# A change to a kernel

A Trainium2 kernel in raw Bass. Each change is traced through the code before it is run; then its result is given, and at the end why.

## The inputs

From the reference program:

~~~python
D_MODEL = 1024
BATCH = 1
SEQ = 512
DEPTH = 1
CHUNK = 64
POOL_WIDTH = D_MODEL // 2
POOL_GROUPS = 4
POOL_GROUP_DIM = POOL_WIDTH // POOL_GROUPS
POOL_WINDOWS = (2, 4, 8, 16)
CONV_WIDTH = D_MODEL // 2
CONV_K = 31
D_FF = 4 * D_MODEL
IN_COLS = POOL_WIDTH + 2 * CONV_WIDTH + 2 * D_MODEL
EPS = 1e-6
NSA_HEADS = 8
NSA_KV_GROUPS = 2
NSA_HPG = NSA_HEADS // NSA_KV_GROUPS
NSA_HEAD_DIM = 64
N_NSA_BRANCH = 3
CMP_LEN = 32
CMP_STRIDE = 16
CMP_HIDDEN = 128
SLC_LEN = 64
SLC_TOPK = 16
WINDOW = 512
Q_BLOCK = 128
FORCE_SCORE = 1.0e4
GLA_HEADS = 4
GLA_DK = 64
GLA_DV = 128
GLA_GATE_RANK = 16
GLA_GATE_TAU = 16.0
GLA_CHUNK = 64
ROPE_THETA = 500000.0
ROPE_DIM = NSA_HEAD_DIM // 4
D_FF_2 = (8 * D_MODEL + 3 * 256 - 1) // (3 * 256) * 256
NEG_INF = -1e30
NSA_Q_COLS = NSA_HEADS * NSA_HEAD_DIM
NSA_KV_COLS = N_NSA_BRANCH * 2 * NSA_KV_GROUPS * NSA_HEAD_DIM
NSA_GATE_COLS = NSA_HEADS * N_NSA_BRANCH
GLA_QK_COLS = GLA_HEADS * GLA_DK
GLA_V_COLS = GLA_HEADS * GLA_DV
def setup_inputs(seed=0):
    out = dict(first_inputs(seed))
    for name, value in second_inputs(seed + 1).items():
        if name != "x":
            out[name + "_2"] = value
    return out
def setup_inputs(seed=0):
    import zlib
    import numpy as np
    out = dict(_drawn_inputs(seed))
    spreads = {}
    factors = {'conv_b': 2.851,
     'conv_ln_b': 5.95,
     'norm_mix_2': 6.48,
     'cmp_pe_k_2': 8.0,
     'cmp_pe_v_2': 38.038,
     'cmp_k_w1_2': 3.97,
     'cmp_k_w2_2': 4.038,
     'gla_gate_b_2': 5.708,
     'gla_norm_2': 8.0,
     'norm_ffn_2': 17.057}
    for name, (base, spread) in spreads.items():
        noise = np.random.default_rng([zlib.crc32(name.encode()), seed]).standard_normal(out[name].shape)
        drawn = base * np.exp(spread * noise) if base else spread * noise
        out[name] = jnp.asarray(drawn.astype(out[name].dtype))
    for name, factor in factors.items():
        out[name] = (out[name] * factor).astype(out[name].dtype)
    return out
~~~

## The kernel

This version passes the check below. Parts that the changes do not touch are left out, as marked.

~~~python
import itertools
import numpy as np
import concourse.bass as bass
from concourse import mybir
from contextlib import ExitStack
P = 128
T = 512
D = 1024
KT = D // P
TT = T // P
POOL_G = 4
CONV_K = 31
# ... lines 13 to 36 left out
        self.sem, self.n, self.extra = sem, 0, 0
# ... lines 38 to 40 left out
    def wait(self, eng, back=0):
# ... lines 42 to 52 left out
    half = 8
# ... lines 54 to 56 left out
    for base in (0, HD):
# ... lines 58 to 75 left out
def build(nc, a, out):
    f32, f32r, bf16 = mybir.dt.float32, mybir.dt.float32r, mybir.dt.bfloat16
    ALU, ACT, AX = mybir.AluOpType, mybir.ActivationFunctionType, mybir.AxisListType
    ADD, SUB, MUL, MAX = ALU.add, ALU.subtract, ALU.mult, ALU.max
    def at(name, shape, dt, kb):
        return nc.alloc_sbuf_tensor_at(name, [P] + shape, dt, offset=16512 + int(kb * KB))
    def f(ap):
        return ap.bitcast(f32)
    XT = at("x_T", [KT, T], f32, 0)
    HHI, HLO = at("h_hi", [KT, T], f32r, 16), at("h_lo", [KT, T], f32r, 32)
# ... lines 86 to 89 left out
    CB = 96
# ... lines 91 to 94 left out
    EPSB = at("eps", [1], f32, CB + 3.25)
# ... lines 96 to 101 left out
    SB = 105
    SQ = [at(f"sq{i}", [T], f32, SB + 2 * i) for i in range(2)]
    HS = [at(f"h_now{i}", [T], f32, SB + 4 + 2 * i) for i in range(2)]
    SQA, RS, RSTD = (at(n, [T], f32, SB + 8 + 2 * j) for j, n in enumerate(("sq_sum", "root", "rstd")))
    ROOTR, RSTDR = at("root_rows", [P], f32, SB + 10), at("rstd_rows", [P], f32, SB + 10.5)
# ... lines 107 to 125 left out
    Y = at("y_T", [KT, T], f32, R1 + 66)
    HN = at("h_T", [KT, T], f32, R1 + 66)
    FHI = [at(f"f_hi{i}", [KT, T], f32r, R1 + 32 * i) for i in range(2)]
    FLO = [at(f"f_lo{i}", [KT, T], f32r, R1 + 16 + 32 * i) for i in range(2)]
# ... lines 130 to 134 left out
    UHI, ULO = at("u_hi", [KT, T], f32r, R1), at("u_lo", [KT, T], f32r, R1 + 16)
    FF = [at(f"f_now{i}", [T], f32, SB + 2 * i) for i in range(2)]
    G = [nc.alloc_psum_tensor(f"gemm{i}", [P, T], f32) for i in range(4)]
    M = [nc.alloc_psum_tensor(f"misc{i}", [P, T], f32) for i in range(4)]
    ctx = ExitStack()
    sems = {}
    def S(name):
        if name not in sems:
            sems[name] = ctx.enter_context(nc.semaphore(name))
        return sems[name]
    raw_ready = [S(f"raw_ready{i}") for i in range(RING)]
    evac = [S(f"evacuated{i}") for i in range(4)]
    PH, s_at, b_at = {}, 0, 0
    for name, n, bps in [("in", 14, 2), ("pool_out", 2, 4), ("conv_out", 2, 4), ("wo", 4, 2)] + \
            [("up0", 4, 2), ("up1", 4, 2), ("down0", 4, 2), ("up2", 4, 2), ("down1", 4, 2), ("up3", 4, 2),
             ("down2", 4, 2), ("down3", 4, 2)] + \
            [("small", 1, 1), ("gla", 6, 2), ("nsa", 5, 2), ("merge_b", 4, 2), ("merge_a", 4, 2), ("branch2", 4, 4), ("wout", 4, 2),
             ("fup0", 8, 2), ("fup1", 8, 2), ("fdown0", 4, 2), ("fup2", 6, 2), ("fdown1", 4, 2), ("fdown2", 3, 2), ("fdown_end", 1, 4)]:
        PH[name] = (s_at, n, b_at, bps)
        s_at, b_at = s_at + n, b_at + n * bps
    N_SLABS = s_at
    BLOCKS_BEFORE = []
    for s0, n, b0, bps in PH.values():
        BLOCKS_BEFORE += [b0 + j * bps for j in range(n)]
    BLOCKS_BEFORE.append(b_at)
    PIECES = [4 if PH["nsa"][0] + 3 <= s < PH["nsa"][0] + 5 else 3 if PH["branch2"][0] <= s < PH["branch2"][0] + 4 else 2
              for s in range(N_SLABS)]
    def raw_full(s):
        if s in EARLY:
            return S(f"up_raw_ready{EARLY[s]}"), 32
        return raw_ready[SLOT[s]], 16 * sum(PIECES[x] for x in range(s + 1) if x not in EARLY and SLOT[x] == SLOT[s])
    def wide(t):
        return t[:].rearrange("p k c -> p (k c)").rearrange("p (k c) -> p k c", c=2 * SLAB)
# ... lines 168 to 174 stand in the diff
    PREV = {s: RING_SLABS[r - RING] for r, s in enumerate(RING_SLABS) if r >= RING}
    def raw_of(s):
        return EARLY_RAW[EARLY[s]] if s in EARLY else RAW[SLOT[s]]
    def hi_of(s):
        return EARLY_HI[EARLY[s]] if s in EARLY else WHI[SLOT[s]]
    def lo_of(s):
        return EARLY_LO[EARLY[s]] if s in EARLY else WLO[SLOT[s]]
    def part(t, s):
        if s == PH["small"][0]:
            return t[:, :, 0:P]
        return t[:, 0:6, :] if s >= PH["fdown2"][0] else t[:]
    def col(name, j=0, h=False):
        return PV[:, ROW0[name] + j:ROW0[name] + j + 1]
# ... lines 188 to 219 left out
    OBHI, OBLO = at("ob_hi", [4, T], f32r, R1 + 40), at("ob_lo", [4, T], f32r, R1 + 48)
# ... lines 221 to 234 left out
    OAHI, OALO = at("oa_hi", [4, T], f32r, R1 + 66), at("oa_lo", [4, T], f32r, R1 + 56)
# ... lines 236 to 240 left out
    END, HALF = PH["fdown_end"][2], T // 2
# ... lines 242 to 250 left out
    PT_BANK = [(2, 2)] * (STEPS - 2) + [(2, 0)] * 2
# ... lines 252 to 256 left out
    SIDE = [slice(0, HALF), slice(HALF, T)]
    FFN_ROOT, FFN_RSTD = 5, 3
    @block.sync
    def _(sp):
# ... lines 261 to 276 left out
        def halves(s, w, k0, c0, kts=KT):
# ... lines 278 to 280 left out
        def run(name, w, k0=0, c0=0, kts=KT):
            s0, n = PH[name][0:2]
            for j in range(n):
                load(s0 + j, halves(s0 + j, w, k0, c0 + SLAB * j, kts))
# ... lines 285 to 310 left out
        s0 = PH["small"][0]
# ... lines 312 to 314 left out
        for j, c0 in enumerate((C2_QG, C2_KG, C2_VG, C2_VG + SLAB, C2_RG, C2_RG + SLAB,
                                C2_KV, C2_KV + SLAB, C2_KV + 2 * SLAB)):
# ... lines 317 to 322 left out
        s0 = PH["merge_b"][0]
# ... lines 324 to 337 left out
        s0 = PH["branch2"][0]
# ... lines 339 to 363 left out
    def _(pe):
        def gemm(s, m, kts, col0, hi, lo, ready=None):
            pe.wait_ge(evac[m % 4], m // 4 + 1)
            bank, first = G[m % 4], True
            for n, kt in enumerate(kts):
                if ready:
                    ready(n)
                for w, x in ((hi_of, hi), (hi_of, lo), (lo_of, hi)):
                    last = n == len(kts) - 1 and w is lo_of
                    mm = nc.tensor.matmul(bank[:], w(s)[:, kt, col0:col0 + P], x(n), start=first, stop=last)
                    first = False
            mm.then_inc(S("block_full"), 1)
        def slab(s, hi, lo, kts=range(KT), ready=None):
# ... lines 377 to 379 left out
        def h(t):
            return lambda n: t[:, n, :]
        def h_ready(base):
            return lambda n: pe.wait_ge(S("hlo_ready"), base + n + 1)
# ... lines 384 to 402 left out
        def run(name, hi, lo, kts=range(KT), ready=None, lo_slab=0, slabs=None, new_h=None):
            s0, n, _, _ = PH[name]
            n = slabs or n
            for s in range(s0 + lo_slab, s0 + lo_slab + n):
                if new_h and s == s0 + lo_slab:
                    first_slab(s, 2, *new_h)
                else:
                    slab(s, hi, lo, kts, ready)
        def mean_rows(src, start, stop):
            for j in range(TT):
                mm = nc.tensor.matmul(M[0][32 * j:32 * j + 32, 0:P], INV[1024][:, 0:32], src[:, j * P:(j + 1) * P], start=start, stop=stop)
            return mm
        def spread_rstd(bank, n):
            pe.wait_ge(S("rows_inverted"), n)
            for j in range(TT):
                mm = nc.tensor.matmul(bank[:, j * P:(j + 1) * P], SEL[:, j:j + 1].broadcast_to([P, P]), RSTDR[:], start=True, stop=True)
            mm.then_inc(S("rstd_spread"), 1)
# ... lines 420 to 435 left out
        nc.tensor.matmul(M[0][:], INV[D][:], DIAG[:].rearrange("p t n -> p (t n)"), start=True, stop=True).then_inc(S("mean_ready"), 1)
# ... lines 437 to 447 left out
        pe.wait_ge(S("lo_done"), s + 1)
# ... lines 449 to 455 left out
        def half_depth(name, j, hi, lo, first=0, count=4):
            s0, _, b0, _ = PH[name]
            pe.wait_ge(S("lo_done"), s0 + j + 1)
            for b in range(first, first + count):
                m = b0 + 4 * j + b
                pe.wait_ge(evac[m % 4], m // 4 + 1)
# ... lines 462 to 465 left out
                mm.then_inc(S("block_full"), 1)
# ... lines 467 to 472 left out
        half_depth("pool_out", 0, PHI, PLO, 0, 1)
        pe.wait_ge(S("ln_inverted"), 1)
        for j in range(TT):
            mm = nc.tensor.matmul(M[1][:, j * P:(j + 1) * P], SEL[:, j:j + 1].broadcast_to([P, P]), RSTDR[:], start=True, stop=True)
        mm.then_inc(S("ln_spread"), 1)
        half_depth("pool_out", 0, PHI, PLO, 1, 3)
        half_depth("pool_out", 1, PHI, PLO)
        pe.wait_ge(S("clo_ready"), CC)
        for j in range(2):
# ... lines 482 to 498 stand in the diff
            return mm
        def half_spread(half, bank):
            rows = slice(64 * half, 64 * half + 64)
            for j in range(2):
                mm = nc.tensor.matmul(bank[:, j * P:(j + 1) * P], SEL[rows, 2 * half + j:2 * half + j + 1].broadcast_to([64, P]),
                                      RSTDR[rows, :], start=True, stop=True)
            mm.then_inc(S("rstd_spread") if half else S("left_spread"), 1)
        pe.wait_ge(S("lo_done"), PH["wo"][0] + 4)
        wo_end(0, 0, 24)
        wo_end(1, 0, 24)
        wo_end(2, 0, 6)
        pe.wait_ge(S("sq_added"), KT)
        half_mean(0, SQA[:], True, False)
        pe.wait_ge(S("wo_squared"), KT)
        half_mean(0, SQ[1][:], False, True).then_inc(S("left_mean"), 1)
        wo_end(2, 6, 24)
        pe.wait_ge(S("left_inverted"), 1)
# ... lines 516 to 518 left out
        def first_up():
            s, m = PH["up0"][0], PH["up0"][2]
            pe.wait_ge(S("lo_done"), s + 2)
            for b in range(4):
                pe.wait_ge(evac[(m + b) % 4], (m + b) // 4 + 1)
            for half in range(2):
                for k in range(KT):
# ... lines 526 to 528 left out
                        pe.wait_ge(S("hhi_left"), k + 1)
                    for b in range(4):
                        for w in (hi_of, lo_of):
                            nc.tensor.matmul(G[(m + b) % 4][:, SIDE[half]], w(s + b // 2)[:, k, P * (b % 2):P * (b % 2) + P],
                                             HHI[:, k, SIDE[half]], start=half == 0 and k == 0 and w is hi_of, stop=False)
                    if half == 0 and k == 0:
                        half_mean(1, SQA[:], True, False)
                        pe.wait_ge(S("wo_squared"), KT + 1)
                        half_mean(1, SQ[0][:], False, False)
                        pe.wait_ge(S("wo_squared"), KT + 2)
# ... lines 539 to 545 stand in the diff
                mm = mean_rows(Y[:, k, :], k == 0, k == KT - 1)
            mm.then_inc(S("mean_ready"), 1)
            for b in range(4):
                if b == 1:
                    spread_rstd(M[2], 2)
                for k in range(KT):
                    pe.wait_ge(S("hlo_ready"), hlo + k + 1)
                    mm = nc.tensor.matmul(G[(m + b) % 4][:], hi_of(s + b // 2)[:, k, P * (b % 2):P * (b % 2) + P], HLO[:, k, :],
                                          start=False, stop=k == KT - 1)
                mm.then_inc(S("block_full"), 1)
        first_up()
        run("up0", h(HHI), h(HLO), lo_slab=2, slabs=2)
        for ch in range(4):
            if ch:
                run(f"up{ch}", h(HHI), h(HLO))
# ... lines 561 to 572 stand in the diff
                misc[b].wait(pe)
            misc[b].n += 1
            return M[b]
        hlo = H2
        s0, _, m0, _ = PH["small"]
        def plain(j):
            s = s0 + j
            slab(s, h(HHI), h(HLO))
        def first_in():
            blocks = [(s0, 0, m0), (s0 + 1, 0, m0 + 1), (s0 + 1, P, m0 + 2)]
# ... lines 583 to 594 stand in the diff
            mm.then_inc(S("mean_ready"), 1)
            for n, (s, c0, m) in enumerate(blocks):
                if n == 1:
                    spread_rstd(M[2], 4)
                for k in range(KT):
                    pe.wait_ge(S("u_lo_ready"), k + 1)
                    mm = nc.tensor.matmul(G[m % 4][:], hi_of(s)[:, k, c0:c0 + P], ULO[:, k, :], start=False, stop=k == KT - 1)
                mm.then_inc(S("block_full"), 1)
        first_in()
        pe.wait_ge(*evac_at(m0))
# ... lines 605 to 612 left out
        def to_tokens(src, bank, sem):
            for t in range(TT):
                mm = nc.tensor.transpose(bank[:, t * P:(t + 1) * P], src[:, t * P:(t + 1) * P], IDENT[:])
            mm.then_inc(S(sem), 1)
        def v_head(hd):
            pe.wait_ge(*evac_at(BLOCKS_BEFORE[s0 + 3] + hd))
# ... lines 619 to 666 left out
        for j in range(2):
            bank = take(2 + j)
# ... lines 669 to 692 left out
        for hd in range(GLA_H):
            pe.wait_ge(S("gla_sq_ready"), hd + 1)
            bank = take(0) if hd == 0 else bank
# ... lines 696 to 706 left out
        bank = take(2)
# ... lines 708 to 727 left out
        bank = take(0)
# ... lines 729 to 731 left out
        bank = take(1)
# ... lines 733 to 753 left out
        for t in range(TT):
            bank = take(t // 2) if t % 2 == 0 else bank
# ... lines 756 to 759 left out
        sM, _, mM, _ = PH["merge_a"]
# ... lines 761 to 793 left out
        def transpose_probs(step, g):
            t, q = step // 8, step % 4
            pe.wait_ge(S("probs_scaled"), 2 * step + g + 1)
            bank = take(PT_BANK[step][g])
# ... lines 798 to 838 left out
        s0, _, b0, _ = PH["branch2"]
        for bl in (6, 7):
            pe.wait_ge(*evac_at(mM + bl))
        for j in range(4):
            pe.wait_ge(S("lo_done"), s0 + j + 1)
            for b in range(4):
                hi, lo = ((OAHI, OALO), (OBHI, OBLO))[b % 2]
# ... lines 846 to 848 left out
        s0, _, b0, _ = PH["fup0"]
# ... lines 850 to 863 left out
        def end_block(q):
            half, b = q // 2, q % 2
            pe.wait_ge(evac[(END + q) % 4], (END + q) // 4 + 1)
            cols = slice(half * HALF, (half + 1) * HALF)
# ... lines 868 to 897 left out
        pe.wait_ge(*evac_at(END + 2))
# ... lines 899 to 906 left out
        end_mean(1, SQE[:, 1, :], False, True).then_inc(S("mean_ready"), 1)
# ... lines 908 to 914 left out
    def _(act):
        act.dma_start(SETUP[:], a["setup"].rearrange("p (n c) -> p n c", c=P)).then_inc(S("setup_loaded"), 16)
        root = Count(S("root_ready"))
        def split_hi(s):
            if s < N_SLABS:
                act.wait_ge(*raw_full(s))
                if s in PREV:
                    act.wait_ge(S("block_full"), BLOCKS_BEFORE[PREV[s] + 1])
                nc.scalar.activation(part(hi_of(s), s), part(raw_of(s), s), ACT.Copy).then_inc(S("hi_done"), SLABS_AT[s])
        def full(m, i=0, per=0):
            act.wait_ge(S("block_full"), m + 1 + i * per)
        def h_hi(base):
            for k in range(KT):
                act.wait_ge(S("hs_ready"), base + k + 1)
                nc.scalar.activation(HHI[:, k, :], HN[:, k, :], ACT.Copy).then_inc(S("hhi_ready"), 1)
        def run(name, evacuate, lo_slab=0, slabs=None):
            s0, n, b0, bps = PH[name]
            n = slabs or n
            s0, b0 = s0 + lo_slab, b0 + lo_slab * bps
# ... lines 934 to 943 stand in the diff
        act.wait_ge(S("eps_ready"), 1)
        nc.scalar.activation(TMP16[:, 0:1], EPSB[:], ACT.Sqrt)
        for t in range(TT):
            act.wait_ge(S(f"x_loaded{t}"), 16)
            if t:
                act.wait_ge(S("x_squared"), t)
            nc.scalar.activation(XSQ[:], XTOK[:, t, :], ACT.Square, accum_out=SUM4[:, t:t + 1]).then_inc(S("x_squared"), 1)
        act.wait_ge(S("x_squared"), TT)
        root.inc(nc.scalar.activation(ROOT4[:], SUM4[:], ACT.Sqrt, scale=1.0 / D, bias=EPSB[:]))
        for k in (0, 1):
            act.wait_ge(S("x_transposed"), X_ORDER.index(k) + 1)
            nc.scalar.activation(XT[:, k, :], G[k][:], ACT.Copy).then_inc(evac[k], 1)
        split_hi(0)
        h_hi(0)
        split_hi(1)
        for k, b in ((7, 2), (3, 3)):
            act.wait_ge(S("x_transposed"), X_ORDER.index(k) + 1)
            nc.scalar.activation(XT[:, k, :], G[b][:], ACT.Copy).then_inc(evac[b], 1)
        for k in (4, 5, 6):
            act.wait_ge(S("x_transposed"), X_ORDER.index(k) + 1)
            nc.scalar.activation(XT[:, k, :], X_BANKS[k][:], ACT.Copy).then_inc(S("x_upper"), 1)
        def merge_gate(j, m, i):
            full(m, i, 4)
            nc.scalar.activation(GT[:, j + (m - j - 12) + 4 * i, :], G[m % 4][:], ACT.Tanh, scale=0.5).then_inc(evac[m % 4], 1)
        for c in range(CC):
# ... lines 969 to 972 left out
            if c >= 2:
                act.wait_ge(*evac_at(m - 5))
            nc.scalar.activation(SG[c % 2][:], G[m % 4][:], ACT.Tanh, scale=0.5).then_inc(evac[m % 4], 1)
# ... lines 976 to 1006 left out
        nc.scalar.activation(ROOTR[:], M[2][:, 0:P], ACT.Sqrt, bias=EPSB[:]).then_inc(S("ln_rooted"), 1)
        for c in range(CC):
# ... lines 1009 to 1011 left out
            nc.scalar.activation(SQ[c % 2][:], CV[:, c, :], ACT.Tanh, scale=0.5).then_inc(S("ln_tanh"), 1)
            if c >= 1:
                act.wait_ge(S("silu_ready"), c)
                nc.scalar.activation(CHI[:, c - 1, :], CV[:, c - 1, :], ACT.Copy, scale=0.5).then_inc(S("chi_ready"), 1)
        act.wait_ge(S("silu_ready"), CC)
        nc.scalar.activation(CHI[:, CC - 1, :], CV[:, CC - 1, :], ACT.Copy, scale=0.5).then_inc(S("chi_ready"), 1)
        split_hi(16)
        split_hi(17)
        for k in range(KT):
            act.wait_ge(S("merged_ready"), k + 1)
            nc.scalar.activation(HHI[:, k, :], HS[k % 2][:], ACT.Copy, scale=0.5).then_inc(S("hhi_ready"), 1)
            if k == 3:
                split_hi(18)
        s0, _, b0, _ = PH["wo"]
        for k in range(KT):
            m = b0 + k
            if k % 2 == 0:
                split_hi(s0 + k // 2 + 1)
            if k == KT - 3:
                for s in (s0 + 5, s0 + 6):
                    act.wait_ge(*raw_full(s))
                    nc.scalar.activation(hi_of(s)[:], raw_of(s)[:], ACT.Copy).then_inc(S("early_hi"), 1)
            if k == KT - 2:
                nc.scalar.activation(TMP16[:, 0:1], EPSB[:], ACT.Sqrt)
            cols = SIDE[0] if k >= 6 else slice(0, T)
            full(m)
            act.wait_ge(S("sq_added"), max(k, 1))
            nc.scalar.activation(SQ[k % 2][:, cols], G[m % 4][:, cols], ACT.Square).then_inc(S("wo_squared"), 1)
            nc.scalar.activation(Y[:, k, cols], G[m % 4][:, cols], ACT.Copy).then_inc(evac[m % 4], 1)
        def root_of_rows(n, root=None):
            act.wait_ge(S("mean_ready"), n)
            if root:
# ... lines 1044 to 1053 stand in the diff
        act.wait_ge(S("left_mean"), 1)
        nc.scalar.activation(ROOTR[0:64, :], M[0][0:64, 0:P], ACT.Sqrt, bias=EPSB[0:64]).then_inc(S("left_rooted"), 1)
        wo_right(0)
        h_left(0)
        h_left(1)
        wo_right(1)
        h_left(2)
        h_left(3)
        act.wait_ge(S("mean_ready"), 2)
        nc.scalar.activation(ROOTR[64:128, :], M[0][64:128, 0:P], ACT.Sqrt, bias=EPSB[64:128]).then_inc(S("rows_rooted"), 1)
        for k in range(4, KT):
            h_left(k)
        for k in range(KT):
            act.wait_ge(S("x_ready"), k + 1)
            nc.scalar.activation(HHI[:, k, SIDE[1]], XT[:, k, SIDE[1]], ACT.Copy, scale=col("norm_mlp_pre", k)).then_inc(S("hhi_ready"), 1)
            nc.scalar.activation(Y[:, k, :], XT[:, k, :], ACT.Square).then_inc(S("x1_squared"), 1)
        root_of_rows(3)
        act.wait_ge(S("rstd_spread"), 2)
        nc.scalar.activation(RSTD[:], M[2][:], ACT.Copy).then_inc(S("mlp_rstd"), 1)
        def up_evac(ch):
            def evacuate(j, m, i):
                r = ch * KT + j + 4 * i
                act.wait_ge(*evac_at(m, i, 4))
                act.wait_ge(S("hlo_ready"), 3 * KT + r - 1)
                nc.scalar.activation(FF[j % 2][:], RL[j % 2][:], ACT.Square)
                nc.scalar.activation(FHI[ch % 2][:, j + 4 * i, :], RL[j % 2][:], ACT.Square).then_inc(S("fhi_ready"), 1)
# ... lines 1080 to 1082 left out
        def first_copy(j, m, i):
            full(m, i, 4)
            nc.scalar.activation(Y[:, j + 4 * i, :], G[m % 4][:], ACT.Copy).then_inc(evac[m % 4], 1)
        def last_square(base):
            def evacuate(j, m, i):
                act.wait_ge(*evac_at(m, i, 4))
                act.wait_ge(S("sq_added"), base + max(j, 1) + 4 * i)
                nc.scalar.activation(SQ[j % 2][:], Y[:, j + 4 * i, :], ACT.Square).then_inc(S("ysq_ready"), 1)
            return evacuate
        run("up0", up_evac(0))
        run("up1", up_evac(1))
        run("down0", first_copy)
        run("up2", up_evac(2))
# ... lines 1096 to 1113 stand in the diff
        h_hi(KT)
        s0, _, m0, _ = PH["small"]
        A_, same = nc.scalar.activation, Count(S("scalar_step"))
        def split(j):
            split_hi(s0 + j)
        def copy_out(m, dst, func=ACT.Copy, **kw):
            full(m)
            A_(dst, G[m % 4][:], func, **kw).then_inc(evac[m % 4], 1)
        split(3)
        act.wait_ge(S("gates_T"), 1)
        A_(GTH[:], M[1][:, 0:TT * 64].rearrange("p (t n) -> p t n", n=64)[:, :, 32:56], ACT.Tanh, scale=0.5).then_inc(read[1], 1)
        for j in range(2):
            act.wait_ge(read[2 + j], 1)
            same.inc(A_(SQ[j][:], QL[:, j, :], ACT.Abs))
# ... lines 1128 to 1131 left out
        for j in range(2):
            same.wait(act, 1 - j)
            A_(HS[j][:], SQ[j][:], ACT.Ln, bias=ONEB[:]).then_inc(S("softplus_ready"), 1)
        split(4)
        act.wait_ge(*evac_at(m0 + 3))
        act.wait_ge(*evac_at(m0 + 4))
# ... lines 1138 to 1140 left out
        def v_out(hd):
            act.wait_ge(S("v_T"), hd + 1)
            A_(VG[:, :, hd, :], M[hd][:].rearrange("p (c d) -> p c d", d=P), ACT.Copy).then_inc(read[hd], 1)
# ... lines 1144 to 1148 left out
        def r_out(hd):
            full(m0 + 9 + hd)
            A_(RG[:, hd, :], G[(m0 + 9 + hd) % 4][:], ACT.Tanh, scale=0.5).then_inc(S("r_tanh"), 1)
# ... lines 1152 to 1239 left out
        sM, _, mM, _ = PH["merge_a"]
# ... lines 1241 to 1282 left out
        s0 = PH["branch2"][0]
# ... lines 1284 to 1294 left out
        s0, _, b0, _ = PH["wout"]
        last = x_square(2 * KT)
# ... lines 1297 to 1308 left out
        def gate_up(name, ch):
            s0, n, b0, _ = PH[name]
# ... lines 1311 to 1326 left out
        s0, _, b0, _ = PH["fdown2"]
        last = x_square(3 * KT)
# ... lines 1329 to 1334 left out
        def end_square(q):
            act.wait_ge(*evac_at(END + q))
            cols = slice(q // 2 * HALF, (q // 2 + 1) * HALF)
# ... lines 1338 to 1355 left out
    def _(dve):
        V = nc.vector
        V.memset(EPSB[:], EPS).then_inc(S("eps_ready"), 1)
# ... lines 1359 to 1365 left out
        def split_lo(s):
            if s < N_SLABS:
                dve.wait_ge(S("hi_done"), s + 1)
                V.tensor_tensor(part(lo_of(s), s), part(raw_of(s), s), f(part(hi_of(s), s)), SUB).then_inc(S("lo_done"), SLABS_AT[s])
        def full(m, i=0, per=0):
            dve.wait_ge(S("block_full"), m + 1 + i * per)
        def residual(gain, factor):
            for k in range(KT):
                V.scalar_tensor_tensor(Y[:, k, :], Y[:, k, :], col(gain, k), factor[:], MUL, MUL).then_inc(S("y_scaled"), 1)
                if k:
                    dve.wait_ge(S("y_scaled"), scaled[0] + k)
                    V.tensor_tensor(XT[:, k - 1, :], XT[:, k - 1, :], Y[:, k - 1, :], ADD).then_inc(S("x_ready"), 1)
            dve.wait_ge(S("y_scaled"), scaled[0] + KT)
            V.tensor_tensor(XT[:, KT - 1, :], XT[:, KT - 1, :], Y[:, KT - 1, :], ADD).then_inc(S("x_ready"), 1)
            scaled[0] += KT
        scaled = [0]
        def run(name, evacuate, lo_slab=0, slabs=None):
            s0, n, b0, bps = PH[name]
            n = slabs or n
            s0, b0 = s0 + lo_slab, b0 + lo_slab * bps
# ... lines 1386 to 1395 stand in the diff
        dve.wait_ge(S("rows_transposed"), 1)
        V.tensor_copy(PV[:, 0:N_ROWS], M[0][:, 0:N_ROWS]).then_inc(S("cols_ready"), 1)
        dve.wait_ge(S("setup_loaded"), 16)
        V.tensor_copy(IDENT[:], SETUP[:, 0, :]).then_inc(S("ident_copied"), 1)
        dve.wait_ge(S("x_transposed"), 1)
        V.tensor_copy(XT[:, 2, :], G[2][:]).then_inc(S("x_first"), 1)
        dve.wait_ge(S("root_ready"), 1)
        step.inc(V.reciprocal(ROOT4[:], ROOT4[:]))
        step.wait(dve)
        V.scalar_tensor_tensor(DIAG[:], SETUP[:, 0:1, :].broadcast_to([P, TT, P]), float(D),
                               ROOT4[:].unsqueeze(2).broadcast_to([P, TT, P]), MUL, MUL).then_inc(S("diagonals_ready"), 1)
        dve.wait_ge(S("mean_ready"), 1)
        dve.wait_ge(S("cols_ready"), 1)
        dve.wait_ge(S("x_first"), 1)
        for k in range(KT):
            if k in (0, 1, 2):
                x = XT[:, k, :]
                if k < 2:
                    dve.wait_ge(evac[k], 1)
# ... lines 1415 to 1420 left out
            V.scalar_tensor_tensor(HN[:, k, :], x, col("norm_mix_pre", k), M[0][:] if k < 3 else RSTD[:], MUL, MUL).then_inc(S("hs_ready"), 1)
        for k in range(KT):
            dve.wait_ge(S("hhi_ready"), k + 1)
            V.tensor_tensor(HLO[:, k, :], HN[:, k, :], f(HHI[:, k, :]), SUB).then_inc(S("hlo_ready"), 1)
        dve.wait_ge(S("lo_done"), 1)
# ... lines 1426 to 1541 left out
        def merged_lo(k):
            dve.wait_ge(S("hhi_ready"), KT + k + 1)
            V.scalar_tensor_tensor(HLO[:, k, :], HS[k % 2][:], 0.5, f(HHI[:, k, :]), MUL, SUB).then_inc(S("hlo_ready"), 1)
# ... lines 1545 to 1551 left out
        def merge(name, hi_base, scale):
            s0, n, b0, bps = PH[name]
            for i in range(n // 2):
                for j in range(2):
                    split_lo(s0 + j + 1 + 2 * i)
                    for q in range(2):
                        k = 2 * j + q
                        for side in range(2):
# ... lines 1560 to 1562 left out
                            V.scalar_tensor_tensor(gt, gt, 1.0, G[m % 4][:], ADD, MUL).then_inc(evac[m % 4], 1)
                    for q in range(2):
                        k = 2 * j + q
                        dve.wait_ge(S("hhi_ready"), hi_base + k + 1 + 4 * i)
                        V.scalar_tensor_tensor(HLO[:, k + 4 * i, :], HS[k % 2][:], scale, f(HHI[:, k + 4 * i, :]), MUL, SUB).then_inc(S("hlo_ready"), 1)
        def nothing(j, m, i):
            pass
        s0, _, b0, _ = PH["wo"]
        for j in range(4):
            if j == 3:
                for i in range(2):
                    s = PH["up0"][0] + 1 + i
                    dve.wait_ge(S("early_hi"), i + 1)
                    V.tensor_tensor(lo_of(s)[:], raw_of(s)[:], f(hi_of(s)[:]), SUB)
            split_lo(s0 + j + 1)
        def invert_rows(n):
# ... lines 1579 to 1590 stand in the diff
        V.reciprocal(RSTDR[0:64, :], ROOTR[0:64, :]).then_inc(S("left_inverted"), 1)
        dve.wait_ge(S("left_spread"), 1)
        dve.wait_ge(*evac_at(mw + KT - 1))
        for k in range(KT):
            scaled_half(0, k)
            if k:
                x_half(0, k - 1)
            if k == 5:
                dve.wait_ge(S("rows_rooted"), 1)
# ... lines 1600 to 1606 stand in the diff
                x_half(1, k - 1)
        x_half(1, KT - 1)
        for k in range(KT):
            dve.wait_ge(S("hhi_ready"), 2 * KT + k + 1)
            V.scalar_tensor_tensor(HLO[:, k, :], XT[:, k, :], col("norm_mlp_pre", k), f(HHI[:, k, :]), MUL, SUB).then_inc(S("hlo_ready"), 1)
        scaled[0] += KT
        invert_rows(2)
        dve.wait_ge(S("mlp_rstd"), 1)
        def up_evac(ch):
            def evacuate(j, m, i):
                r = ch * KT + j + 4 * i
                full(m, i, 4)
                V.scalar_tensor_tensor(RL[j % 2][:], G[m % 4][:], 0.0, RSTD[:], MAX, MUL).then_inc(evac[m % 4], 1)
                dve.wait_ge(S("fhi_ready"), r + 1)
                V.tensor_tensor(FLO[ch % 2][:, j + 4 * i, :], FF[j % 2][:], f(FHI[ch % 2][:, j + 4 * i, :]), SUB).then_inc(S("hlo_ready"), 1)
            return evacuate
        def add_block(j, m, i):
            full(m, i, 4)
            y = Y[:, j + 4 * i, :]
            V.tensor_tensor(y, y, G[m % 4][:], ADD).then_inc(evac[m % 4], 1)
        run("up0", up_evac(0))
        run("up1", up_evac(1))
        run("down0", nothing)
        run("up2", up_evac(2))
# ... lines 1631 to 1641 stand in the diff
        invert_rows(4)
        s0, _, m0, _ = PH["small"]
        split_lo(s0 + 2)
        dve.wait_ge(S("mlp_rstd"), 2)
        def scaled_out(m, dst, by=1.0):
            full(m)
            V.scalar_tensor_tensor(dst, G[m % 4][:], by, RSTD[:], MUL, MUL).then_inc(evac[m % 4], 1)
        scaled_out(m0, SMALL[:])
        for k in range(KT):
            V.scalar_tensor_tensor(HN[:, k, :], XT[:, k, :], col("norm_mix_2", k), RSTD[:], MUL, MUL).then_inc(S("hs_ready"), 1)
        for j in range(2):
            scaled_out(m0 + 1 + j, QG[:, j, :], GLA_DK ** -0.5)
        for k in range(KT):
            dve.wait_ge(S("hhi_ready"), 3 * KT + k + 1)
            V.tensor_tensor(HLO[:, k, :], HN[:, k, :], f(HHI[:, k, :]), SUB).then_inc(S("hlo_ready"), 1)
        split_lo(s0 + 3)
# ... lines 1658 to 1662 left out
        V.tensor_scalar(GATES[:], GTH[:], 0.5, 0.5, MUL, ADD).then_inc(S("gates_ready"), 1)
        dve.wait_ge(S("masks_small"), 1)
        for j in range(2):
            dve.wait_ge(S("decay_in"), j + 1)
            V.tensor_scalar(QL[:, j, :], M[2 + j][:], col("gla_gate_b_2", j), None, ADD).then_inc(read[2 + j], 1)
# ... lines 1668 to 1670 left out
        for j in range(2):
# ... lines 1672 to 1674 left out
            V.tensor_tensor_scan(CUM[:, j, :], RESET[:], QL[:, j, :], 0.0, MUL, ADD).then_inc(S("cum_ready"), 1)
# ... lines 1676 to 1814 left out
        def oa_lo(t):
            dve.wait_ge(S("oa_hi_ready"), t + 1)
            cols = slice(t * P, (t + 1) * P)
# ... lines 1818 to 1840 left out
        s0, _, b0, _ = PH["wout"]
# ... lines 1842 to 1854 left out
        def gate_up(name, ch):
            s0, n, b0, _ = PH[name]
# ... lines 1857 to 1882 left out
        s0, _, b0, _ = PH["fdown2"]
# ... lines 1884 to 1887 left out
        def end_add(q):
            full(END + q)
            k, cols = 6 + q % 2, slice(q // 2 * HALF, (q // 2 + 1) * HALF)
# ... lines 1891 to 1906 left out
    def _(pool):
# ... lines 1908 to 1910 left out
        def window_sum(g):
            pool.wait_ge(*evac_at(2 * CC + g))
            src = UP[g % 2]
            for l in range(g + 1):
                sh, lo = 1 << l, (2 << l) - 1
# ... lines 1916 to 1929 left out
        ins.then_inc(S("lo_done"), 1)
# ... lines 1931 to 1935 left out
        def merge_sum(name, base, lo_base):
            s0, n, b0, bps = PH[name]
            for i in range(n // 2):
                for k in range(4):
                    m = b0 + 2 * k + 1
                    pool.wait_ge(*evac_at(m, i, 8))
                    pool.wait_ge(*evac_at(m - 1, i, 8))
                    pool.wait_ge(S("hlo_ready"), lo_base + k - 1 + 4 * i)
                    Q.tensor_tensor(HS[k % 2][:], GT[:, k + 4 * i, :], GT[:, KT + k + 4 * i, :], ADD).then_inc(S("merged_ready"), 1)
        for k in range(KT):
            pool.wait_ge(*evac_at(PH["pool_out"][2] + k))
            pool.wait_ge(*evac_at(PH["conv_out"][2] + k))
            if k >= 2:
                pool.wait_ge(S("hlo_ready"), KT + k - 1)
            Q.tensor_tensor(HS[k % 2][:], GT[:, k, :], GT[:, KT + k, :], ADD).then_inc(S("merged_ready"), 1)
        def add_squares(n, mean_at, ready):
            pool.wait_ge(S("mean_ready"), mean_at)
            Q.memset(SQA[:], 0.0).then_inc(S("sq_added"), 1)
# ... lines 1954 to 1965 stand in the diff
        pool.wait_ge(S("gla_consts"), 32)
        Q.tensor_copy(LEVM[:], LEV32[:]).then_inc(S("masks_small"), 1)
        Q.memset(ONEB[:], 1.0).then_inc(S("ones_ready"), 1)
        pool.wait_ge(S("block_full"), BLOCKS_BEFORE[PH["small"][0] + 3])
        Q.memset(A[:], 0.0).then_inc(S("attn_zero"), 1)
        pool.wait_ge(S("mean_ready"), 5)
        pool.dma_start(COS[:], a["c_cos"]).then_inc(S("rope_loaded"), 16)
        def decayed_k(l, at_):
            for j in range(2):
# ... lines 1975 to 1977 left out
                Q.tensor_tensor(KLS[l % 2][:, j, :], KG[:, j, :], SQ[j][:], MUL).then_inc(S("kl_ready"), 1)
# ... lines 1979 to 1990 left out
        def cos_part(n):
            x = KR[:, n, :] if n < 2 else QR[:, n - 2, :]
            pool.wait_ge(*evac_at(mk + (2, 4, 6, 7, 8, 9)[n]))
# ... lines 1994 to 2039 left out
            Q.tensor_tensor(SQA[:, 0:HALF], SQA[:, 0:HALF], SQE[:, b, 0:HALF], ADD).then_inc(S("sq_added"), 1)
# ... lines 2041 to 2062 left out
~~~

## The check

Each version is built for the chip and then run in the instruction-level simulator with its race detector on. The run must end, and the outputs must be finite and agree with the reference within bounds. A version can fail by a data race, a semaphore race, a deadlock, NaN or inf, wrong values, a read of memory that it has not written, or a refusal by the build. The simulator fills memory that was never written with NaN and refuses most reads of bytes that still belong to an earlier tile. The race detector takes semaphore waits and drains, with what follows from them, as order. Queue order serves between TensorE's matmuls and transposes, except in the row-tile case below; on another engine it does not order a compute instruction's write after an earlier compute instruction's read, whatever the distance. It also counts as data races, when nothing orders them, two engines on one PSUM bank and 32-partition quadrant, reads included; two matmuls from different row tiles of one tiling mode into one bank and quadrant; and two Pool instructions in which different Q7 cores both read or both write the same 16 partitions, the cores being counted from each operand's start partition. A wait on an engine's compute instruction covers its earlier compute instructions. Most reads of SBUF or PSUM bytes last written under another tensor's name are refused, padding included.

## Change 1, to the kernel above

~~~diff
--- before.py
+++ after.py
@@ -168,7 +168,7 @@
     def evac_at(m, i=0, per=0):
         return evac[m % 4], m // 4 + 2 + i * (per // 4)
     EARLY = {PH["up0"][0] + 1: 0, PH["up0"][0] + 2: 1, PH["small"][0]: 2}
-    SLABS_AT = [3 if s == PH["up0"][0] else 1 for s in range(N_SLABS)]
+    SLABS_AT = [3 if s == PH["up0"][0] else 2 if s == PH["small"][0] + 1 else 1 for s in range(N_SLABS)]
     EARLY_RAW, EARLY_HI, EARLY_LO = UPRAW + [SMRAW], UPHI + [SMHI], UPLO + [SMLO]
     RING_SLABS = [s for s in range(N_SLABS) if s not in EARLY]
     SLOT = {s: r % RING for r, s in enumerate(RING_SLABS)}
@@ -482,17 +482,21 @@
             half_depth("conv_out", j, CHI, CLO)
         hlo = KT
         run("wo", h(HHI), h(HLO), ready=h_ready(hlo), slabs=3)
-        def wo_end(q, first, last):
-            s, m = PH["wo"][0] + 3, PH["wo"][2] + 6 + q % 2
+        def end_by_halves(name, hi, lo, q, first, last):
+            s, m = PH[name][0] + 3, PH[name][2] + 6 + q % 2
             bank = G[m % 4] if q < 2 else M[q]
             if first == 0 and q < 2:
                 pe.wait_ge(evac[m % 4], m // 4 + 1)
             for n in range(first, last):
-                w, x = ((hi_of, HHI), (hi_of, HLO), (lo_of, HHI))[n % 3]
+                w, x = ((hi_of, hi), (hi_of, lo), (lo_of, hi))[n % 3]
                 mm = nc.tensor.matmul(bank[:, 0:HALF], w(s)[:, n // 3, P * (q % 2):P * (q % 2) + P], x[:, n // 3, SIDE[q // 2]],
                                       start=n == 0, stop=n == 23)
             if last == 24:
-                mm.then_inc(S("block_full") if q < 2 else S("wo_right_full"), 1)
+                mm.then_inc(S("block_full") if q < 2 else S("right_full"), 1)
+        def wo_end(q, first, last):
+            end_by_halves("wo", HHI, HLO, q, first, last)
+        def down_end(q, first, last):
+            end_by_halves("down3", FHI[1], FLO[1], q, first, last)
         def half_mean(half, src, start, stop):
             for j in (2 * half, 2 * half + 1):
                 mm = nc.tensor.matmul(M[0][32 * j:32 * j + 32, 0:P], INV[1024][:, 0:32], src[:, j * P:(j + 1) * P], start=start, stop=stop)
@@ -539,7 +543,7 @@
                         half_mean(1, SQ[1][:], False, True).then_inc(S("mean_ready"), 1)
                     if half == 0 and k == 3:
                         pe.wait_ge(S("rows_inverted"), 1)
-                        pe.wait_ge(S("wo_right_read"), 1)
+                        pe.wait_ge(S("right_read"), 1)
                         half_spread(1, M[2])
             for k in range(KT):
                 pe.wait_ge(S("x1_squared"), k + 1)
@@ -561,12 +565,19 @@
             if ch:
                 c = ch - 1
                 run(f"down{c}", h(FHI[c % 2]), h(FLO[c % 2]), ready=h_ready(hlo + KT * (c + 1)))
-        run("down3", h(FHI[1]), h(FLO[1]), ready=h_ready(hlo + KT * 4))
+        run("down3", h(FHI[1]), h(FLO[1]), ready=h_ready(hlo + KT * 4), slabs=3)
+        pe.wait_ge(S("lo_done"), PH["down3"][0] + 4)
+        down_end(0, 0, 24)
+        down_end(1, 0, 24)
+        down_end(2, 0, 6)
         pe.wait_ge(S("sq_added"), 2 * KT)
-        mean_rows(SQA[:], True, False)
+        half_mean(0, SQA[:], True, False)
         pe.wait_ge(S("ysq_ready"), KT)
-        mean_rows(SQ[1][:], False, True).then_inc(S("mean_ready"), 1)
-        spread_rstd(M[1], 3)
+        half_mean(0, SQ[1][:], False, True).then_inc(S("left_mean"), 1)
+        down_end(2, 6, 24)
+        pe.wait_ge(S("left_inverted"), 2)
+        half_spread(0, M[1])
+        down_end(3, 0, 24)
         misc = [Count(x) for x in read]
         def take(b):
             if misc[b].n or misc[b].extra:
@@ -583,12 +594,26 @@
             pe.wait_ge(S("lo_done"), s0 + 2)
             for _, _, m in blocks:
                 pe.wait_ge(evac[m % 4], m // 4 + 1)
-            for k in range(KT):
-                pe.wait_ge(S("u_hi_ready"), k + 1)
-                for s, c0, m in blocks:
-                    for w in (hi_of, lo_of):
-                        nc.tensor.matmul(G[m % 4][:], w(s)[:, k, c0:c0 + P], UHI[:, k, :],
-                                         start=k == 0 and w is hi_of, stop=False)
+            for half in range(2):
+                for k in range(KT):
+                    if half:
+                        pe.wait_ge(S("u_hi_ready"), k + 1)
+                    else:
+                        pe.wait_ge(S("u_hi_left"), k + 1)
+                    for s, c0, m in blocks:
+                        for w in (hi_of, lo_of):
+                            nc.tensor.matmul(G[m % 4][:, SIDE[half]], w(s)[:, k, c0:c0 + P], UHI[:, k, SIDE[half]],
+                                             start=half == 0 and k == 0 and w is hi_of, stop=False)
+                    if half == 0 and k == 1:
+                        half_mean(1, SQA[:], True, False)
+                        pe.wait_ge(S("right_squared"), 1)
+                        half_mean(1, SQ[0][:], False, False)
+                        pe.wait_ge(S("right_squared"), 2)
+                        half_mean(1, SQ[1][:], False, True).then_inc(S("mean_ready"), 1)
+                    if half == 0 and k == 5:
+                        pe.wait_ge(S("rows_inverted"), 3)
+                        pe.wait_ge(S("right_read"), 3)
+                        half_spread(1, M[2])
             for k in range(KT):
                 pe.wait_ge(S("x1_squared"), KT + k + 1)
                 mm = mean_rows(Y[:, k, :], k == 0, k == KT - 1)
@@ -934,10 +959,7 @@
             for i in range(n // 2):
                 for j in range(2):
                     s = s0 + 2 * i + j + 1
-                    if s == PH["small"][0]:
-                        split_hi(s)
-                        split_hi(s + 1)
-                    elif s not in EARLY:
+                    if s not in EARLY:
                         split_hi(s)
                     for b in range(bps):
                         evacuate(bps * j + b, b0 + bps * j + b, i)
@@ -1044,10 +1066,10 @@
                 act.wait_ge(S("rows_inverted"), root - 1)
             nc.scalar.activation(ROOTR[:], M[0][:, 0:P], ACT.Sqrt, bias=EPSB[:]).then_inc(S("rows_rooted"), 1)
         def wo_right(b):
-            act.wait_ge(S("wo_right_full"), b + 1)
+            act.wait_ge(S("right_full"), b + 1)
             act.wait_ge(S("sq_added"), KT)
             nc.scalar.activation(SQ[b][:, SIDE[1]], M[2 + b][:, 0:HALF], ACT.Square).then_inc(S("wo_squared"), 1)
-            nc.scalar.activation(Y[:, 6 + b, SIDE[1]], M[2 + b][:, 0:HALF], ACT.Copy).then_inc(S("wo_right_read"), 1)
+            nc.scalar.activation(Y[:, 6 + b, SIDE[1]], M[2 + b][:, 0:HALF], ACT.Copy).then_inc(S("right_read"), 1)
         def h_left(k):
             act.wait_ge(S("x_left"), k + 1)
             nc.scalar.activation(HHI[:, k, SIDE[0]], XT[:, k, SIDE[0]], ACT.Copy, scale=col("norm_mlp_pre", k)).then_inc(S("hhi_left"), 1)
@@ -1096,18 +1118,45 @@
         run("down1", nothing)
         run("up3", up_evac(3))
         run("down2", nothing)
-        square = last_square(KT)
-        def last_of_down(j, m, i):
-            if j + 4 * i == KT - 1:
+        s0, _, b0, _ = PH["down3"]
+        small = PH["small"][0]
+        for k in range(KT):
+            if k in (0, 2, 4):
+                split_hi(s0 + k // 2 + 1)
+            if k == 4:
+                act.wait_ge(*raw_full(small))
+                nc.scalar.activation(part(hi_of(small), small), part(raw_of(small), small), ACT.Copy).then_inc(S("early_hi"), 1)
+            if k == 6:
                 nc.scalar.activation(TMP16[:, 0:1], EPSB[:], ACT.Sqrt)
-            square(j, m, i)
-        run("down3", last_of_down)
-        root_of_rows(4)
-        split_hi(PH["small"][0] + 2)
+                split_hi(small + 1)
+            cols = SIDE[0] if k >= 6 else slice(0, T)
+            act.wait_ge(*evac_at(b0 + k))
+            act.wait_ge(S("sq_added"), KT + max(k, 1))
+            nc.scalar.activation(SQ[k % 2][:, cols], Y[:, k, cols], ACT.Square).then_inc(S("ysq_ready"), 1)
+        def down_right(b):
+            act.wait_ge(S("right_read"), 3 + b)
+            act.wait_ge(S("sq_added"), 2 * KT)
+            nc.scalar.activation(SQ[b][:, SIDE[1]], Y[:, 6 + b, SIDE[1]], ACT.Square).then_inc(S("right_squared"), 1)
+        def u_left(k):
+            act.wait_ge(S("x_left"), KT + k + 1)
+            nc.scalar.activation(UHI[:, k, SIDE[0]], XT[:, k, SIDE[0]], ACT.Copy, scale=col("norm_mix_2", k)).then_inc(S("u_hi_left"), 1)
+        act.wait_ge(S("left_mean"), 2)
+        nc.scalar.activation(ROOTR[0:64, :], M[0][0:64, 0:P], ACT.Sqrt, bias=EPSB[0:64]).then_inc(S("left_rooted"), 1)
+        down_right(0)
+        u_left(0)
+        u_left(1)
+        down_right(1)
+        u_left(2)
+        u_left(3)
+        act.wait_ge(S("mean_ready"), 4)
+        nc.scalar.activation(ROOTR[64:128, :], M[0][64:128, 0:P], ACT.Sqrt, bias=EPSB[64:128]).then_inc(S("rows_rooted"), 1)
+        for k in range(4, KT):
+            u_left(k)
         for k in range(KT):
             act.wait_ge(S("x_ready"), KT + k + 1)
-            nc.scalar.activation(UHI[:, k, :], XT[:, k, :], ACT.Copy, scale=col("norm_mix_2", k)).then_inc(S("u_hi_ready"), 1)
+            nc.scalar.activation(UHI[:, k, SIDE[1]], XT[:, k, SIDE[1]], ACT.Copy, scale=col("norm_mix_2", k)).then_inc(S("u_hi_ready"), 1)
             nc.scalar.activation(Y[:, k, :], XT[:, k, :], ACT.Square).then_inc(S("x1_squared"), 1)
+        split_hi(PH["small"][0] + 2)
         root_of_rows(5)
         act.wait_ge(S("rstd_spread"), 4)
         nc.scalar.activation(RSTD[:], M[2][:], ACT.Copy).then_inc(S("mlp_rstd"), 1)
@@ -1386,10 +1435,7 @@
             for i in range(n // 2):
                 for j in range(2):
                     s = s0 + j + 1 + 2 * i
-                    if s == PH["small"][0]:
-                        split_lo(s)
-                        split_lo(s + 1)
-                    elif s not in EARLY:
+                    if s not in EARLY:
                         split_lo(s)
                     for b in range(bps):
                         evacuate(bps * j + b, b0 + bps * j + b, i)
@@ -1579,12 +1625,12 @@
             dve.wait_ge(S("rows_rooted"), n)
             V.reciprocal(RSTDR[:], ROOTR[:]).then_inc(S("rows_inverted"), 1)
         mw = PH["wo"][2]
-        def scaled_half(half, k):
+        def scaled_half(half, k, gain="norm_mix_post"):
             bank, sem = ((M[1], "y_left"), (M[2], "y_scaled"))[half]
             y = Y[:, k, SIDE[half]]
-            V.scalar_tensor_tensor(y, y, col("norm_mix_post", k), bank[:, 0:HALF], MUL, MUL).then_inc(S(sem), 1)
-        def x_half(half, k):
-            dve.wait_ge(S("y_scaled") if half else S("y_left"), k + 1)
+            V.scalar_tensor_tensor(y, y, col(gain, k), bank[:, 0:HALF], MUL, MUL).then_inc(S(sem), 1)
+        def x_half(half, k, base=0):
+            dve.wait_ge(S("y_scaled") if half else S("y_left"), base + k + 1)
             x = XT[:, k, SIDE[half]]
             V.tensor_tensor(x, x, Y[:, k, SIDE[half]], ADD).then_inc(S("x_ready") if half else S("x_left"), 1)
         dve.wait_ge(S("left_rooted"), 1)
@@ -1600,7 +1646,7 @@
                 V.reciprocal(RSTDR[64:128, :], ROOTR[64:128, :]).then_inc(S("rows_inverted"), 1)
         x_half(0, KT - 1)
         dve.wait_ge(S("rstd_spread"), 1)
-        dve.wait_ge(S("wo_right_read"), 2)
+        dve.wait_ge(S("right_read"), 2)
         for k in range(KT):
             scaled_half(1, k)
             if k:
@@ -1631,11 +1677,49 @@
         run("down1", add_block)
         run("up3", up_evac(3))
         run("down2", add_block)
-        run("down3", add_block)
-        invert_rows(3)
+        s0, _, b0, _ = PH["down3"]
+        small = PH["small"][0]
+        for k in range(6):
+            if k % 2 == 0:
+                split_lo(s0 + k // 2 + 1)
+            if k == 4:
+                dve.wait_ge(S("early_hi"), 3)
+                V.tensor_tensor(part(lo_of(small), small), part(raw_of(small), small), f(part(hi_of(small), small)), SUB)
+            add_block(k, b0 + k, 0)
+        def add_left(k):
+            full(b0 + k)
+            y = Y[:, k, SIDE[0]]
+            V.tensor_tensor(y, y, G[(b0 + k) % 4][:, 0:HALF], ADD).then_inc(evac[(b0 + k) % 4], 1)
+        def add_right(b):
+            dve.wait_ge(S("right_full"), 3 + b)
+            y = Y[:, 6 + b, SIDE[1]]
+            V.tensor_tensor(y, y, M[2 + b][:, 0:HALF], ADD).then_inc(S("right_read"), 1)
+        add_left(6)
+        split_lo(small + 1)
+        add_left(7)
+        dve.wait_ge(S("left_rooted"), 2)
+        V.reciprocal(RSTDR[0:64, :], ROOTR[0:64, :]).then_inc(S("left_inverted"), 1)
+        add_right(0)
+        dve.wait_ge(S("left_spread"), 2)
+        dve.wait_ge(S("ysq_ready"), KT)
+        for k in range(KT):
+            scaled_half(0, k, "norm_mlp_post")
+            if k:
+                x_half(0, k - 1, KT)
+            if k == 1:
+                add_right(1)
+            if k == 5:
+                dve.wait_ge(S("rows_rooted"), 3)
+                V.reciprocal(RSTDR[64:128, :], ROOTR[64:128, :]).then_inc(S("rows_inverted"), 1)
+        x_half(0, KT - 1, KT)
         dve.wait_ge(S("rstd_spread"), 3)
-        dve.wait_ge(S("ysq_ready"), KT)
-        residual("norm_mlp_post", M[1])
+        dve.wait_ge(S("right_squared"), 2)
+        for k in range(KT):
+            scaled_half(1, k, "norm_mlp_post")
+            if k:
+                x_half(1, k - 1, KT)
+        x_half(1, KT - 1, KT)
+        scaled[0] += KT
         for k in range(KT):
             dve.wait_ge(S("u_hi_ready"), k + 1)
             V.scalar_tensor_tensor(ULO[:, k, :], XT[:, k, :], col("norm_mix_2", k), f(UHI[:, k, :]), MUL, SUB).then_inc(S("u_lo_ready"), 1)
@@ -1954,12 +2038,12 @@
             for j in range(KT - 1 if n < 3 else KT - 2):
                 pool.wait_ge(*ready(j))
                 pool.wait_ge(S("sq_added"), KT * n + 1 + j)
-                cols = SIDE[0] if n == 0 and j == KT - 2 else slice(0, T)
+                cols = SIDE[0] if n < 2 and j == KT - 2 else slice(0, T)
                 Q.tensor_tensor(SQA[:, cols], SQA[:, cols], SQ[j % 2][:, cols], ADD).then_inc(S("sq_added"), 1)
         b0 = PH["wo"][2]
         add_squares(0, 1, lambda j: (S("wo_squared"), j + 1))
         add_squares(1, 3, lambda j: (S("ysq_ready"), j + 1))
-        pool.wait_ge(S("block_full"), PH["small"][2])
+        pool.wait_ge(S("right_full"), 4)
         pool.dma_start(LEV32[:], a["c_level"].rearrange("p (l t) -> p l t", t=P)).then_inc(S("gla_consts"), 16)
         pool.dma_start(RESET[:], a["c_reset"]).then_inc(S("gla_consts"), 16)
         pool.dma_start(SIN[:], a["c_sin"]).then_inc(S("rope_loaded"), 16)
~~~

### Trace

1. The diff, in order.
- `SLABS_AT` gives slab small+1 a weight of 2 (`hi_done`, `lo_done`).
- `wo_end` becomes `end_by_halves`, shared with `down_end` (FHI[1], FLO[1], G banks, M[2], M[3]). `wo_right_full` and `wo_right_read` become `right_full` and `right_read`.
- PE: down3 runs three slabs, then halves, `half_mean`, and `half_spread` into M[1]. `first_in` runs by halves and contains the right mean and right spread (M[0], M[2]).
- ACT: `run` loses its small branch. down3 is written out, with `down_right`, `u_left`, a split root, and a later `split_hi(small+2)`.
- DVE: the same for `run`; `add_left`, `add_right` and two half residuals replace `residual`.
- Pool: the last SQA addition of n=1 is left-only. The constant loads wait on `right_full` 4.

2. Slab counters. ACT runs `split_hi` on s0+1, s0+2, s0+3 at k=0, 2, 4, which brings `hi_done` to small. Slab small signals `early_hi`: up0's two early slabs gave 2, so this gives 3, and DVE waits for 3. Then `split_hi(small + 1)` adds 2, making small+2, exactly what `split_lo(small+1)` awaits. Its own increment of 2 makes `lo_done` small+2, the value `first_in` needs. That wait also covers DVE's earlier unsignalled write of small's low part. The counters agree.

3. Could reuse of down3's last weight slab be too early? `block_full` reaches b0+8 after q=0 and q=1, while q=2 and q=3 still read `hi_of(s0+3)`. RING's value is left out. With a ring of at least two, `split_hi(small+1)` replaces at latest slab s0+2, fully read by b0+6. The next split, small+2, stands after ACT's wait on `mean_ready` 4, which PE signals after `down_end(3, 0, 24)`. The place of that split behind that wait closes the question.

4. SQ and SQA. Pool n=0 leaves `sq_added` at 8, its n=1 memset makes 9, and addition j makes 10+j. ACT at k=6 waits for 14, so j=4 has read SQ[0]. At k=7 it waits for 15, so j=5 has read SQ[1]. `down_right` waits for 16. Its right columns are disjoint from Pool's left read at j=6 and from PE's left read of SQ[1]. The left mean is SQA (blocks 0 to 6) plus SQ[1] (block 7). The right mean is SQA (0 to 5) plus both right halves. Every block is counted once.

5. Semaphore totals across wo and down3.
- `right_full`: 2 from wo, then 3 and 4; DVE waits 3+b and Pool waits 4.
- `right_read`: ACT gives 1 and 2, DVE gives 3 and 4. DVE waited for 2 before reaching down3, so the two incrementers are ordered.
- `mean_ready`: 1, 2, 3, then 4 right and 5 for the x square.
- `rows_rooted` and `rows_inverted`: 1, 2, 3, then 4 through `root_of_rows(5)` and `invert_rows(4)`.
- `rstd_spread`: 1, 2, 3, 4. `left_mean`, `left_rooted`, `left_inverted` and `left_spread` each reach 2.
- `y_left`, `x_left`, `y_scaled` and `x_ready` each start the second pass at 8, and the base KT gives waits of 9 to 16. `scaled[0] += KT` follows, so a later `residual` starts from 16.

6. Can the engines lock?
- At k=4 ACT signals `early_hi` after waiting only for adds 0 to 3; DVE waits for it before add 4, having split s0+3. The load of small is in omitted sync lines.
- At k=6 ACT splits small+1 before it awaits add 6; DVE adds 6 left, then awaits that split. No cycle.
- PE sends `left_mean` 2 and runs q=2 without a wait. ACT roots the left rows, DVE inverts, PE spreads and runs q=3. DVE's `add_right(0)` needs `right_full` 3, sent before PE waits for `left_inverted`.
- PE at first_in k=1 needs `u_hi_left` 2, hence `x_left` 10, produced at DVE k=2. DVE at k=1 did `add_right(1)`, needing q=3, already issued. ACT `down_right(1)` then gives `right_squared` 2.
- DVE at k=5 needs `rows_rooted` 3. ACT first does u_left(3), needing `x_left` 12, sent at DVE k=4, then `mean_ready` 4 from PE's k=1. PE's k=5 needs `u_hi_left` 6, available after DVE's k=6. The chain runs through.

7. PSUM banks. ACT reads M[0] partitions 0 to 63 while PE may write partitions 64 to 127. The Trainium skill's "PSUM — Partial Sum Buffer" says different quadrants of a bank may be accessed together. The later `mean_rows` into M[0] follows `rows_inverted` 3 and `left_inverted` 2, so both root reads are over. M[2] is read by `add_right(0)` before `right_read` 3, which PE awaits before `half_spread(1, M[2])`; the same wait separates the full-row group from the 64-row tile. M[1] and M[2] are distinct banks for the two row tiles. M[3] has no reader left from wo, since DVE waited `right_read` 2 and PE depends on its later evacuations. The next spread into M[2] waits for `rows_inverted` 4, issued after DVE's residual and ordered after its M[2] reads through `x_ready`.

8. Accumulation in `first_in`. Only half 0, k=0, high weight has start, and that page says it clears the bits of the whole 2 KiB bank. The first right-half matmul finds clear bits and overwrites; later ones add. ULO then adds over all 512 columns. G for m0, m0+1, m0+2 needs adds 4, 5 and left add 6, all evacuated. In `down_end(2)`, split 6/24, the intervening means go to M[0], so the partial sum survives.

9. Y, XT and UHI. `scaled_half(0, k)` overwrites Y left after `ysq_ready` 8, so the squares have read it and DVE's adds are complete. The right pass waits `right_squared` 2, which follows both right adds. Right add 6 reads down2's result; PE's evacuation wait for block 6 followed all of down2, so `right_full` orders it. x_half waits on its scaling. ACT squares XT into Y only after `x_ready`, which covers both halves. UHI lies on FHI[0], last read by down2, long finished. DVE's ULO waits `u_hi_ready`, later on ACT than `u_left`.

10. ROOTR and RSTDR. The full root write follows `mean_ready` 5, behind both inversions. The full inversion follows `left_spread` 2 and `rstd_spread` 3, so PE has read both halves.

11. Overlays on FHI[1] and FLO[1]. `block_full` b0+8 no longer means they are free. Pool's loads now wait `right_full` 4, after all down3 matmuls. Any sync load gated on the old count is in lines not printed; nothing printed shows one. SMHI and SMLO are written two blocks earlier than before; their addresses are also omitted, and down3's operands and Y would have been live in the old order too.

12. Weighing. No fault follows from printed lines. The riskiest new access is the right half of down3 reading weights and FHI[1] after `block_full` is complete; Pool's `right_full` 4 and ACT's `mean_ready` 4 before the next overwriting split close it. The residual doubt is an omitted sync load or alias. A pass is expected.

Verdict before the run: it passes the check (chance of passing: 80 in 100).

### Result

The version passed the check. It also gave the right result on a Trainium2 chip.

## Why change 1 passed

A near version failed with a data race:

~~~text
RaceCondition: Single-core race (core 0)
READ(f_lo1_115) without proper synchronization with prior op WRITE(level_masks32_143) that updates gla_consts to 16, but this READ only waited on gla_consts >= 0. The prior op is SDMA packets on SWDGE queue 0 (qPoolDynamic) engines 0,1,2,3,4,5,6,7,8,9,10,11,12,13,14,15 (#0 on engine 0).
Prior Instruction I-12347 :  PL DMACopy wait:S[block_full]>=116 out=[dt.float32@level_masks32_143_set:[[1024, 128], [1, 1024]]] in=[dt.float32@in_c_level_set:[[1024, 128], [1, 1024]]] queue=qPoolDynamic mode=Copy oob_is_err=True cce_op=AluOpType.bypass single_packet=False ant_dge_precooked=False  update:S[gla_consts]+=16
[cut]
~~~

From that version to this one:

~~~diff
--- before.py
+++ after.py
@@ -2044,5 +2044,5 @@
         add_squares(0, 1, lambda j: (S("wo_squared"), j + 1))
         add_squares(1, 3, lambda j: (S("ysq_ready"), j + 1))
-        pool.wait_ge(S("block_full"), PH["small"][2])
+        pool.wait_ge(S("right_full"), 4)
         pool.dma_start(LEV32[:], a["c_level"].rearrange("p (l t) -> p l t", t=P)).then_inc(S("gla_consts"), 16)
         pool.dma_start(RESET[:], a["c_reset"]).then_inc(S("gla_consts"), 16)
~~~

The place most likely to break was the overlay of Pool's constants on `FLO[1]`. Summing the phase table gives down3 blocks 108 to 115, so `PH["small"][2]` is 116, the value in the message. Before the change, `block_full` 116 meant that all down3 matmuls were done.

After it, `down_end(0, 0, 24)` and `down_end(1, 0, 24)` already bring the count to 116. q=2 and q=3 still read the right halves of `FHI[1]` and `FLO[1]`, and signal `right_full` 3 and 4. This version holds Pool's loads with `pool.wait_ge(S("right_full"), 4)`. wo gives only 2, so 4 requires the last matmul of q=3, and a wait on it covers PE's earlier ones.

The near version kept the old wait. Its message shows the DMA into `level_masks32` with `wait:S[block_full]>=116`, racing with a read of `f_lo1` that waited on `gla_consts >= 0`. The reading instruction is not named. It is likely a `lo` matmul of q=2 or q=3, since the earlier ones are covered by count 116. The overlap of addresses comes from the message, as the line placing `LEV32` is left out.

The deciding rule, that a DMA may write an overlay only behind a wait or drain that covers the last compute instruction reading those bytes, comes from the check's description and the message.

The trace in hindsight. The forecast was right. Step 11 decided it: "`block_full` b0+8 no longer means they are free", with Pool's wait on `right_full` 4 as the closing line; step 12 named the same access. The recount agrees: b0+8 is 108+8 = 116, `sq_added` ends at 16, and `x_left` 10, 12 and 14 come at k=2, 4 and 6. One statement is false, without effect on the verdict: step 7 lets PE write partitions 64 to 127 of M[0] while ACT reads 0 to 63. PE next writes them in `half_mean(1, ...)`, after `pe.wait_ge(S("left_inverted"), 2)`, and DVE signals that only after ACT's left root, so semaphores already order the two. Step 3 (RING), step 6 (the load of small) and step 11 (sync loads, SMHI and SMLO addresses) rested on left-out lines. The pass settles these doubts for the simulator, and the chip run gave the right result.

To carry over. When the last blocks of a phase are split and their second halves signal a new semaphore, check every wait on the old block count that guards an overlay of the phase's operands, DMA loads on other queues included.
